# A change to a kernel

A Trainium2 kernel in raw Bass. Each change is traced through the code before it is run; then its result is given, and at the end why.

## The inputs

From the reference program:

~~~python
D_MODEL = 1024
BATCH = 1
SEQ = 256
DEPTH = 2
CTX_LEN = 256
GRID_W = 64
N_MIXERS = 4
Q_BLOCK = 128
ROPE_THETA = 10000.0
NORM_EPS = 1e-6
N_MOD = 9
D_FF = 2816
NEG_INF = -1e30
DA_QK_DIM = 64
DA_HEADS = D_MODEL // (2 * DA_QK_DIM)
DA_V_DIM = 2 * DA_QK_DIM
DA_QKV = 2 * DA_HEADS * 2 * DA_QK_DIM + DA_HEADS * DA_V_DIM
GA_HEAD_DIM = 128
GA_HEADS = D_MODEL // GA_HEAD_DIM
GA_KV_HEADS = 2
MLA_HEADS = 16
MLA_Q_RANK = 256
MLA_KV_RANK = 128
MLA_NOPE_DIM = 64
MLA_ROPE_DIM = 32
MLA_V_DIM = 64
SWA_HEAD_DIM = 64
SWA_HEADS = D_MODEL // SWA_HEAD_DIM
SWA_KV_HEADS = 2
WINDOW = 128
BAND = Q_BLOCK + 2 * WINDOW
DEPTH_2 = 1
HEAD_DIM = 64
DSA_GROUPS = ((128, 1), (512, 4), (2048, 16))
DSA_HEADS_PER_GROUP = 4
DSA_HEADS = DSA_HEADS_PER_GROUP * len(DSA_GROUPS)
MOBA_HEADS = 8
MOBA_BLOCK = 256
MOBA_TOPK = 3
MOBA_Q_CHUNK = 64
D_FF_2 = ((8 * D_MODEL // 3 + 127) // 128) * 128
DSA_WIDTH = DSA_HEADS * HEAD_DIM
MOBA_WIDTH = MOBA_HEADS * HEAD_DIM
EPS = 1e-6
NEG = -1e30
def setup_inputs(seed=0):
    out = dict(first_inputs(seed))
    for name, value in second_inputs(seed + 1).items():
        if name != "x":
            out[name + "_2"] = value
    return out
def setup_inputs(seed=0):
    import zlib
    import numpy as np
    out = dict(_drawn_inputs(seed))
    spreads = {}
    factors = {'da_subln': 4.321,
     'ga_q_norm': 8.0,
     'ga_k_norm': 8.0,
     'norm_ffn1_2': 8.0,
     'norm_mix_2': 8.0,
     'norm_ffn2_2': 23.447,
     'norm_final_2': 8.123}
    for name, (base, spread) in spreads.items():
        noise = np.random.default_rng([zlib.crc32(name.encode()), seed]).standard_normal(out[name].shape)
        drawn = base * np.exp(spread * noise) if base else spread * noise
        out[name] = __import__('jax').numpy.asarray(drawn.astype(out[name].dtype))
    for name, factor in factors.items():
        out[name] = (out[name] * factor).astype(out[name].dtype)
    return out
~~~

## The kernel

This version passes the check below. Parts that the changes do not touch are left out, as marked.

~~~python
import numpy as np
import concourse.bass as bass
import concourse.mybir as mybir
D = 1024
CH = D // 128
CTX, SEQ = 256, 256
TOK = CTX + SEQ
FULL, LAT = slice(0, TOK), slice(CTX, TOK)
DFF = 2816
FCH = DFF // 128
EPS = 1e-6
MASKED = -1e30
GRID_W = 64
THETA = 10000.0
RING = 4
TW = 1024
DA_HEADS, DA_QK = 8, 64
GA_HEADS, GA_KV, GA_DIM = 8, 2, 128
DSA_GROUPS = ((128, 1), (512, 4), (2048, 16))
DSA_HPG = 4
MOBA_HEADS, HEAD64 = 8, 64
LAMBDA_INIT = 0.2
ADA_CHUNKS = 9 * D // 512
ADA_SLOTS = 6
ADA_TILE = 2048
MODS = 9 * CH
COL = {}
# ... lines 28 to 32 left out
NCOL = _at
TAB = {"ident": 0, "rot": 128, "da_cos": 256, "da_sin": 512, "ga_cos": 768, "ga_sin": 1024}
NTAB = 1280
DIST = {("dsa", 0): 0, ("dsa", 1): 384, ("moba", 0): 1152, ("moba", 1): 1280}
NDIST = 1536
# ... lines 38 to 43 left out
    for n, (kind, tok_in, tok_out, layer, part) in enumerate(spec):
# ... lines 45 to 51 left out
def out_parts(kind):
    return [(0, 8), (8, 15), (15, 22)] if kind == "ffn" else [(0, 8)]
def mixer_plan(kind, t0):
    sets, t, idx, U = [], t0, 0, 0
    def item(what, s, g, tok, **more):
        nonlocal t, idx
        it = {"what": what, "s": s, "g": g, "tok": tok, "t": t, "idx": idx, "norm": False, "rope": False, **more}
        t, idx = t + 1, idx + 1
        return it
# ... lines 61 to 67 left out
    elif kind == "ga":
        kv = None
        for h in range(GA_HEADS):
            g = h // (GA_HEADS // GA_KV)
            items = []
            if h % (GA_HEADS // GA_KV) == 0:
                kv = [item("k", h, 0, FULL, norm=True, rope=True, par=g % 2), item("v", h, 0, FULL, par=g % 2)]
                items += kv
            items.append(item("q", h, 0, LAT, norm=True, rope=True, par=h % 2))
            sets.append({"s": h, "items": items, "q": items[-1:], "k": kv[:1], "v": kv[1:],
                         "units": [{"qt": qt, "keys": TOK, "ocol": qt * 128} for qt in (2, 3)]})
    else:
        for s in range(6):
            ng = 3 if s < 2 else 1
            items = [item(w, s, g, LAT, par=s % 2) for g in range(ng) for w in "qkv"]
# ... lines 83 to 85 left out
    for st in sets:
        st["first_unit"] = U
        for u in st["units"]:
            u.update(U=U, set=st, tiles=u["keys"] // 128)
            U += 1
        st["last_unit"] = U - 1
    order, turns, ropes, norms = [], 0, 0, 0
    def add(op, x):
        nonlocal turns, ropes, norms
        entry = [op, x, None]
        if op in ("ss", "rot", "vtr", "T", "oss"):
            entry[2] = turns
            turns += 1
        if op == "rot":
            ropes += 1
            x["rope_n"] = ropes
        if op == "ss":
            norms += 1
            x["norm_n"] = norms
        if op in ("ss", "vtr"):
            x["turn"] = entry[2]
        order.append(entry)
    def add_T(u):
        blocks = [(g, kt) for g in range(len(u["set"]["v"])) for kt in range(u["tiles"])]
        u["blocks"] = blocks
        for a in range(0, len(blocks), 4):
            add("T", (u, a, min(a + 4, len(blocks))))
        u["turn"] = turns - 1
    def preps(it):
        return [op for op, on in (("ss", it["norm"]), ("rot", it["rope"]), ("vtr", it["what"] == "v")) if on]
    for it in sets[0]["items"]:
        add("proj", it)
    for stage in range(2):
        for it in sets[0]["items"]:
            if len(preps(it)) > stage:
                add(preps(it)[stage], it)
    for s, st in enumerate(sets):
        nxt = sets[s + 1]["items"] if s + 1 < len(sets) else []
        nu = len(st["units"])
        late = []
        add("S", st["units"][0])
        for n, u in enumerate(st["units"]):
            mine = nxt[n * len(nxt) // nu:(n + 1) * len(nxt) // nu] if len(nxt) >= nu else nxt[n:n + 1]
            if kind == "ga" and len(nxt) == 3:
                mine = nxt[:2] if n == 0 else nxt[2:]
            for it in mine:
                add("proj", it)
            if n + 1 < nu:
                add("S", st["units"][n + 1])
            add_T(u)
            if n == 0 and s and kind == "da":
                add("oss", sets[s - 1])
            now, late = late, []
            for it in mine:
                p = preps(it)
                if p:
                    now.append((p[0], it))
                if len(p) > 1:
                    late.append((p[1], it))
            for op, it in now:
                add(op, it)
            add("PV", u)
        for op, it in late:
            add(op, it)
        add("O", st)
    if kind == "da":
        add("oss", sets[-1])
    return order, idx
def build(nc, A):
    F32, F32R = mybir.dt.float32, mybir.dt.float32r
    ACT, ALU, AX = mybir.ActivationFunctionType, mybir.AluOpType, mybir.AxisListType
    BLOCKS, N_TILES = sub_blocks()
    EXP_SET, SILU_SET, SIG_SET = "natural_log_exp_and_others", "silu_and_others", "sigmoid_and_others"
# ... lines 159 to 164 left out
    def region(start):
        at = [start]
        def take(name, shape, dt=F32):
            t = nc.alloc_sbuf_tensor_at(name, [128, *shape], dt, offset=at[0])
            at[0] += (int(np.prod(shape)) * 4 + 31) // 32 * 32
            return t
        return take, at
    take, _ = region(H0)
    h = take("h", [CH, TOK])
    take, _ = region(U0)
    u_hi, u_lo = take("u_hi", [CH, TOK], F32R), take("u_lo", [CH, TOK], F32R)
    take, _ = region(U0)
    y = take("y", [CH, TOK])
    take, _ = region(U0)
    final = take("final", [CH, SEQ])
    take, _ = region(GU0)
    gu_hi, gu_lo = take("gu_hi", [FCH, TOK], F32R), take("gu_lo", [FCH, TOK], F32R)
    take, _ = region(GU0)
    ada_ring = take("ada_ring", [ADA_SLOTS, ADA_TILE])
    mrow = take("mrow", [9 * D])
    take, _ = region(GU0)
# ... lines 186 to 188 left out
    q_st, k_st = take("q_st", [2, 768]), take("k_st", [2, 768])
# ... lines 190 to 196 left out
    o_hi, o_lo = take("o_hi", [CH, TOK], F32R), take("o_lo", [CH, TOK], F32R)
# ... lines 198 to 206 left out
    take, _ = region(MIX0 - (2 * SEQ + 2 * 768 + 2 * 768 + 2048) * 4)
    sig_a, sig_b, mg = take("sig_a", [2, SEQ]), take("sig_b", [2, SEQ]), take("mg", [2, SEQ])
    take, _ = region(RING0)
# ... lines 210 to 226 left out
    take, _ = region(silu_at)
# ... lines 228 to 230 left out
    psum = nc.alloc_psum_tensor("psum", [128, 8, 512], F32)
    SHARED, PVB, SSY, SSH = 3, 2, 6, 7
    ident, rot = tab[:, 0:128], tab[:, 128:256]
# ... lines 234 to 238 left out
    hi_ready, lo_ready, tile_used = sem("hi_ready"), sem("lo_ready"), sem("tile_used")
# ... lines 240 to 252 left out
    MS = {}
    for kind in ("da", "ga", "b2"):
# ... lines 255 to 261 left out
    def conds(b):
        if b["layer"] is None:
            return [(b["tok"], None)]
        both = [(slice(0, CTX), 2 * b["layer"] + 1), (LAT, 2 * b["layer"])]
        return both if b["tok"] == FULL else both[1:]
    def width(tok):
        return tok.stop - tok.start
    plans = {b["kind"]: mixer_plan(b["kind"], b["t_body"]) for b in BLOCKS if b["kind"] != "ffn"}
    def item_stage(it):
        n = width(it["tok"])
        off = it["g"] * SEQ
        if it["what"] == "v":
            return vT[:, off:off + n]
        return (q_st if it["what"] == "q" else k_st)[:, it["par"], off:off + n]
    def latents(it):
        n = width(it["tok"])
        off = it["g"] * SEQ + n - SEQ
        return (q_st if it["what"] == "q" else k_st)[:, it["par"], off:off + SEQ]
    def v_tile(it, kt):
        off = it["g"] * SEQ + kt * 128
        return v_st[:, it["par"], off:off + 128]
    def scores_of(kind, u):
        b0 = 4 + 2 * (u["U"] % 2)
        if kind == "da":
            return psum[:, b0:b0 + 2, 0:u["keys"]]
        n = u["keys"] * len(u["set"]["v"])
        return psum[:, b0:b0 + 2, :].rearrange("p a b -> p (a b)")[:, 0:n]
    def slope_col(kind, u, g):
        s = u["set"]["s"]
        n = DSA_HPG * g + 2 * s + u["j"] if s < 2 else len(DSA_GROUPS) * DSA_HPG + 2 * (s - 2) + u["j"]
        c = COL["slopes"] + n
        return col[:, c:c + 1]
    def exps_through(kind, U):
        return (2 if kind == "da" else 1) * (U + 1)
# ... lines 296 to 307 left out
        def load(src, t, slot, cols):
            sp.wait_ge(lo_ready, t + 1)
            sp.dma_start(w_raw[:, slot, 0:cols], src).then_inc(raw_landed[slot], 16)
        def load_whole(dram, t0, count):
            loops = count // RING
            with sp.Fori(0, loops) as i:
                for j in range(RING):
                    src = dram[bass.ds(i * RING + j, 1)].rearrange("o p c -> p (o c)")
                    load(src, i * RING + (t0 + j), (t0 + j) % RING, TW)
            for n in range(loops * RING, count):
                load(dram[n], t0 + n, (t0 + n) % RING, TW)
# ... lines 319 to 349 left out
    def _(pool):
        def rest(t, slot):
            pool.wait_ge(hi_ready, t + 1)
            pool.wait_ge(tile_used, t + 1)
            pool.tensor_tensor(w_lo[:, slot, :], w_raw[:, slot, :], w_hi[:, slot, :].bitcast(F32),
                               ALU.subtract).then_inc(lo_ready, 1)
        loops = N_TILES // RING
        with pool.Fori(0, loops) as i:
            for j in range(RING):
                rest(i * RING + j, j)
        for t in range(loops * RING, N_TILES):
            rest(t, t % RING)
    @block.scalar
    def _(act):
        logs = [0]
        scalar = nc.scalar
        def head(t, slot, cols=TW, i=0, per=0):
            act.wait_ge(raw_landed[slot], i * (per // RING * 16) + 16 * (t // RING + 1))
            scalar.activation(w_hi[:, slot, 0:cols], w_raw[:, slot, 0:cols], ACT.Copy).then_inc(hi_ready, 1)
        def tile_done(t, i=0, per=0):
            act.wait_ge(tile_used, i * per + (t + 1 + USED0))
        def refill(t, i=0, per=0, last=False):
            if not last:
                head(t + RING, (t + RING) % RING, TW, i, per)
        def rstd(out, ss, count, scale, ready, freed=None):
            ln = scalar.activation(out, ss, ACT.Ln, bias=eps, scale=scale)
            if freed is not None:
                ln.then_inc(freed, 1)
                act.wait_ge(freed, count)
            else:
                ln.then_inc(ln_done, 1)
                logs[0] += 1
                act.wait_ge(ln_done, logs[0])
            scalar.activation(out, out, ACT.Exp, scale=-0.5).then_inc(ready, 1)
# ... lines 384 to 443 left out
            def chunks(i, end):
                for j in range(4):
                    for p in range(len(parts)):
                        t = b["t_out"] + len(parts) * j + p
                        tile_done(t, i, per)
                        if gated and p == len(parts) - 1:
                            act.wait_ge(yacc_ready, i * 4 + (CH * n + j + 1))
                            scalar.activation(sq[:, j % 2, tok], psum[:, 4 + j % 2, tok], ACT.Square)\
                                  .then_inc(ysq_ready, 1)
                        refill(t, i, per, last=end and t + per + RING >= N_TILES)
# ... lines 454 to 461 left out
                rstd(rstd_y[:, tok], psum[:, SSY, tok], None, 1.0 / D, rstd_y_ready)
        def mixer(b):
            kind = b["kind"]
            S = MS[kind]
            order, _ = plans[kind]
            scale = {"da": DA_QK ** -0.5, "ga": GA_DIM ** -0.5, "b2": 1.0}[kind]
            normed = 0
            ss_turn = {}
            for op, x, turn in order:
                if op == "proj":
                    tile_done(x["t"])
                    src = psum[:, x["idx"] % 2, x["tok"]]
                    dst = item_stage(x)
                    if x["norm"]:
                        if x["idx"] - 2 in ss_turn:
                            act.wait_ge(S["turn_ready"], ss_turn[x["idx"] - 2] + 1)
                        ss_turn[x["idx"]] = x["turn"]
                        scalar.activation(dst, src, ACT.Copy)
                        scalar.activation(n_sq[:, x["idx"] % 2, x["tok"]], src, ACT.Square).then_inc(S["proj_evac"], 1)
                    else:
                        s = HEAD64 ** -0.5 if kind == "b2" and x["what"] == "q" else 1.0
                        scalar.activation(dst, src, ACT.Copy, scale=s).then_inc(S["proj_evac"], 1)
                    refill(x["t"])
                elif op == "ss":
                    act.wait_ge(S["turn_ready"], turn + 1)
                    if normed:
                        act.wait_ge(S["normed"], normed)
                    normed += 1
                    rstd(rs[:, x["tok"]], psum[:, SHARED, x["tok"]], turn + 1, 1.0 / GA_DIM, S["rs_ready"], S["turn_free"])
                elif op == "S":
                    U = x["U"]
# ... lines 493 to 504 left out
                elif op == "T":
                    u, a, e = x
                    act.wait_ge(S["turn_ready"], turn + 1)
                    scalar.activation(probT[:, u["U"] % 2, a * 128:e * 128], psum[:, SHARED, 0:(e - a) * 128],
                                      ACT.Copy).then_inc(S["turn_free"], 1)
                elif op == "O":
                    act.wait_ge(S["pv_ready"], x["last_unit"] + 1)
                    s = x["s"]
                    if kind == "da":
                        scalar.activation(o_sq[:, :], psum[:, PVB, :], ACT.Square).then_inc(S["osq_ready"], 1)
                    elif kind == "ga":
                        scalar.activation(o_hi[:, s, LAT], psum[:, PVB, LAT], ACT.Copy).then_inc(S["ohi_ready"], 1)
                    else:
                        for j in range(2):
                            p = slice(64 * j, 64 * j + 64)
                            last = scalar.activation(y_hi[p, s, :], psum[p, PVB, 256 * j:256 * j + 256], ACT.Copy)
                        last.then_inc(S["ohi_ready"], 1)
                elif op == "oss":
                    act.wait_ge(S["turn_ready"], turn + 1)
                    rstd(rs[:, :], psum[:, SHARED, :], turn + 1, 1.0 / 128, S["rs_ready"], S["turn_free"])
                    act.wait_ge(S["on_ready"], x["s"] + 1)
                    scalar.activation(o_hi[:, x["s"], :], o_raw[:, :], ACT.Copy).then_inc(S["ohi_ready"], 1)
        def gates(b):
            scalar.preload_act_table_set(SIG_SET)
# ... lines 529 to 551 left out
    def _(dve):
        vec = nc.vector
# ... lines 554 to 596 left out
        def norm_gain(b, m, c):
            if m is None:
                g = COL["norm2"] + b["part"] * CH + c
                return col[:, g:g + 1]
            return a_col[:, 3 * m + b["part"], c:c + 1]
# ... lines 602 to 606 left out
            def rest(c):
                dve.wait_ge(uhi_ready, CH * n + c + 1)
                full = v1 if b["layer"] is None else ufull
                vec.tensor_tensor(u_lo[:, c, tok], full[:, c % 2, tok], u_hi[:, c, tok].bitcast(F32), ALU.subtract)\
                   .then_inc(u_ready, 1)
# ... lines 612 to 636 left out
        def output(b):
# ... lines 638 to 650 left out
            with dve.Fori(0, 2) as i:
                for j in range(4):
# ... lines 653 to 659 left out
                    dve.wait_ge(yacc_ready, i * 4 + (CH * n + j + PAIR0))
                    vec.tensor_tensor(sqsum[:, tok], sqsum[:, tok], sq[:, j % 2, tok], ALU.add).then_inc(yacc_ready, 1)
            dve.wait_ge(rstd_y_ready, n + 1)
            def add(c):
                dve.wait_ge(ymul_ready, CH * n + c + 1)
                vec.tensor_tensor(h[:, c, tok], h[:, c, tok], y[:, c, tok], ALU.add).then_inc(h_ready, 1)
            dve.wait_ge(y_evac, CH * n + CH + PAIR0)
            for c in range(CH):
# ... lines 668 to 671 left out
        def mixer(b):
            kind = b["kind"]
            S = MS[kind]
            order, _ = plans[kind]
            scale = {"da": DA_QK ** -0.5, "ga": GA_DIM ** -0.5, "b2": 1.0}[kind]
            cos, sin = (tab[:, TAB[f"{kind}_{w}"]:TAB[f"{kind}_{w}"] + SEQ] if kind != "b2" else None for w in ("cos", "sin"))
            waiting = []
            t_turn = {}
            n_rs = 0
            biased = 0
            def combine(u):
                U = u["U"]
                n = u["keys"] * (len(u["set"]["v"]) if kind == "b2" else 1)
                maps = 2 if kind == "da" else 1
                dve.wait_ge(S["exp_done"], exps_through(kind, U))
                vec.reciprocal(stat[:, U % 4, 6:6 + maps], stat[:, U % 4, 4:4 + maps]).then_inc(S["recip"], 1)
                dve.wait_ge(S["recip"], U + 1)
                if U >= 2:
                    dve.wait_ge(S["turn_ready"], t_turn[U - 2] + 1)
                out = pcomb[:, U % 2, 0:n]
                if kind != "da":
                    vec.tensor_scalar(out, prob[:, U % 2, 0:n], stat[:, U % 4, 6:7], None, ALU.mult).then_inc(S["pc_ready"], 1)
                    return
                vec.tensor_tensor(stat[:, U % 4, 7:8], stat[:, U % 4, 7:8], neg_lam, ALU.mult)
                vec.tensor_scalar(prob[:, U % 2, 0:n], prob[:, U % 2, 0:n], stat[:, U % 4, 6:7], None, ALU.mult)\
                   .then_inc(S["comb_part"], 1)
                dve.wait_ge(S["comb_part"], U + 1)
                vec.scalar_tensor_tensor(out=out, in0=prob[:, U % 2, 512:512 + n], scalar=stat[:, U % 4, 7:8],
                                         in1=prob[:, U % 2, 0:n], op0=ALU.mult, op1=ALU.add).then_inc(S["pc_ready"], 1)
# ... lines 701 to 704 left out
            for op, x, turn in order:
                if op == "ss":
# ... lines 707 to 709 left out
                    vec.scalar_tensor_tensor(out=item_stage(x), in0=item_stage(x), scalar=gain, in1=rs[:, x["tok"]],
                                             op0=ALU.mult, op1=ALU.mult).then_inc(S["normed"], 1)
                elif op == "rot":
                    if x["norm"]:
                        dve.wait_ge(S["normed"], x["norm_n"])
                    dve.wait_ge(S["turn_ready"], turn + 1)
                    if x["rope_n"] > 1:
                        dve.wait_ge(S["qk_ready"], x["rope_n"] - 1)
                    vec.tensor_tensor(rope_a[:, :], latents(x), cos, ALU.mult)
                    vec.tensor_tensor(rope_b[:, :], psum[:, SHARED, 0:SEQ], sin, ALU.mult).then_inc(S["turn_free"], 1)
                    dve.wait_ge(S["turn_free"], turn + 1)
                    vec.tensor_tensor(latents(x), rope_a[:, :], rope_b[:, :], ALU.add).then_inc(S["qk_ready"], 1)
                elif op == "vtr":
                    dve.wait_ge(S["turn_ready"], turn + 1)
                    n = width(x["tok"])
                    vec.tensor_copy(v_st[:, x["par"], x["g"] * SEQ:x["g"] * SEQ + n], psum[:, SHARED, 0:n])\
                       .then_inc(S["turn_free"], 1)
                elif op == "S":
                    if waiting:
                        combine(waiting.pop())
                    waiting.append(x)
                    U = x["U"]
                    dve.wait_ge(S["s_ready"], U + 1)
                    maps = 2 if kind == "da" else 1
                    if kind == "b2":
                        if U >= 2:
                            dve.wait_ge(S["exp_done"], U - 1)
                        n, ng = x["keys"], len(x["set"]["v"])
                        d0 = DIST["dsa" if ng > 1 else "moba", x["qt"]]
                        for g in range(ng):
                            vec.scalar_tensor_tensor(out=sbias[:, U % 2, g * n:g * n + n], in0=dist[:, d0 + g * n:d0 + g * n + n],
                                                     scalar=slope_col(kind, x, g), in1=scores_of(kind, x)[:, g * n:g * n + n],
                                                     op0=ALU.mult, op1=ALU.add).then_inc(S["biased"], 1)
                        biased += ng
                        x["biased"] = biased
                        dve.wait_ge(S["biased"], biased)
                        src = sbias[:, U % 2, 0:ng * n]
                    else:
                        src = scores_of(kind, x)
                    vec.tensor_reduce(stat[:, U % 4, 0:maps], src, AX.X, ALU.max, negate=True).then_inc(S["max_part"], 1)
                    dve.wait_ge(S["max_part"], U + 1)
                    vec.tensor_scalar(stat[:, U % 4, 2:2 + maps], stat[:, U % 4, 0:maps], scale, None, ALU.mult)\
                       .then_inc(S["max_ready"], 1)
                elif op == "T":
                    u, a, e = x
                    if waiting and waiting[0] is u:
                        combine(waiting.pop())
                    t_turn[u["U"]] = u["turn"]
                elif op == "O":
                    dve.wait_ge(S["pv_ready"], x["last_unit"] + 1)
                    s = x["s"]
                    if kind == "da":
                        dve.wait_ge(S["osq_ready"], s + 1)
                        if s:
                            dve.wait_ge(S["olo_ready"], s)
                        vec.tensor_scalar(o_raw[:, :], psum[:, PVB, :], col[:, COL["subln"]:COL["subln"] + 1],
                                          1.0 - LAMBDA_INIT, ALU.mult, ALU.mult).then_inc(S["o_evac"], 1)
                        continue
                    dve.wait_ge(S["ohi_ready"], s + 1)
                    if kind == "ga":
                        vec.tensor_tensor(o_lo[:, s, LAT], psum[:, PVB, LAT], o_hi[:, s, LAT].bitcast(F32), ALU.subtract)\
                           .then_inc(S["olo_ready"], 1)
                    else:
                        for j in range(2):
                            p = slice(64 * j, 64 * j + 64)
                            last = vec.tensor_tensor(y_lo[p, s, :], psum[p, PVB, 256 * j:256 * j + 256],
                                                     y_hi[p, s, :].bitcast(F32), ALU.subtract)
                        last.then_inc(S["olo_ready"], 1)
                elif op == "oss":
                    s = x["s"]
                    dve.wait_ge(S["rs_ready"], s + 1)
                    dve.wait_ge(S["o_evac"], s + 1)
                    vec.tensor_tensor(o_raw[:, :], o_raw[:, :], rs[:, :], ALU.mult).then_inc(S["on_ready"], 1)
                    dve.wait_ge(S["ohi_ready"], s + 1)
                    vec.tensor_tensor(o_lo[:, s, :], o_raw[:, :], o_hi[:, s, :].bitcast(F32), ALU.subtract)\
                       .then_inc(S["olo_ready"], 1)
        def gates(b):
            t0 = b["t_body"] + 30
# ... lines 788 to 818 left out
    def _(pe):
        mm = nc.tensor.matmul
# ... lines 821 to 838 left out
        def blocks(slot, out, moving, ks, first=0, start=True, stop=True, ready=None):
            for n, k in enumerate(ks):
                if ready is not None:
                    pe.wait_ge(u_ready, ready + k + 1)
                w = slice((first + n) * 128, (first + n + 1) * 128)
                x_hi, x_lo = moving(k)
                mm(out, w_hi[:, slot, w], x_hi, start=start and n == 0, stop=False)
                mm(out, w_hi[:, slot, w], x_lo, start=False, stop=False)
                last = mm(out, w_lo[:, slot, w], x_hi, start=False, stop=stop and n == len(ks) - 1)
            return last
        def split(t, i=0, per=0):
            pe.wait_ge(lo_ready, i * per + (t + 1 + LO0))
            return t % RING
        def pre_norm(b):
            n, tok = b["n"], b["tok"]
            for c in range(CH):
                pe.wait_ge(hsq_ready, CH * n + c + 1)
                mm(psum[:, SSH, tok], ones[:, :], sq[:, c % 2, tok], start=c == 0, stop=c == CH - 1).then_inc(hsq_used, 1)
        def normed(tok):
            return lambda k: (u_hi[:, k, tok], u_lo[:, k, tok])
        def ffn_body(b):
            tok, t0 = b["tok"], b["t_body"]
            with pe.Fori(0, FCH // 2) as i:
                for j in range(2):
                    pe.wait_ge(g_ready, i * 2 + (FCH * b["f"] + j + 1))
                    for n in range(2):
                        t = t0 + 2 * j + n
                        blocks(split(t, i, 4), psum[:, 2 * j + n, tok], normed(tok), range(CH),
                               ready=CH * b["n"] if j + n == 0 else None).then_inc(tile_used, 1)
# ... lines 868 to 893 left out
        def mixer(b):
            kind = b["kind"]
            S = MS[kind]
# ... lines 897 to 900 left out
            def item_ready(it):
                if it["rope"]:
                    pe.wait_ge(S["qk_ready"], it["rope_n"])
                else:
                    pe.wait_ge(S["proj_evac"], it["idx"] + 1)
            def turn_wait(turn):
                if turn:
                    pe.wait_ge(S["turn_free"], turn)
            for op, x, turn in order:
                if op == "proj":
                    if x["idx"] >= 2:
                        pe.wait_ge(S["proj_evac"], x["idx"] - 1)
                    blocks(split(x["t"]), psum[:, x["idx"] % 2, x["tok"]], normed(x["tok"]), range(CH),
                           ready=CH * b["n"] if x["idx"] == 0 else None).then_inc(tile_used, 1)
                elif op == "ss":
                    pe.wait_ge(S["proj_evac"], x["idx"] + 1)
                    turn_wait(turn)
                    mm(psum[:, SHARED, x["tok"]], ones[:, :], n_sq[:, x["idx"] % 2, x["tok"]], start=True, stop=True)\
                        .then_inc(S["turn_ready"], 1)
                elif op == "rot":
                    if x["norm"]:
                        pe.wait_ge(S["normed"], x["norm_n"])
                    else:
                        pe.wait_ge(S["proj_evac"], x["idx"] + 1)
                    turn_wait(turn)
                    mm(psum[:, SHARED, 0:SEQ], rot, latents(x), start=True, stop=True).then_inc(S["turn_ready"], 1)
                elif op == "vtr":
                    pe.wait_ge(S["proj_evac"], x["idx"] + 1)
                    turn_wait(turn)
                    src = item_stage(x)
                    for kt in range(width(x["tok"]) // 128):
                        last = nc.tensor.transpose(psum[:, SHARED, kt * 128:(kt + 1) * 128],
                                                   src[:, kt * 128:(kt + 1) * 128], ident)
                    last.then_inc(S["turn_ready"], 1)
                elif op == "S":
                    U, st, n = x["U"], x["set"], x["keys"]
# ... lines 937 to 942 left out
                        biased += len(st["v"])
                        freed[U] = biased
                    elif U >= 2:
                        pe.wait_ge(S["exp_done"], exps_through(kind, U - 2))
                    out = scores_of(kind, x)
                    if kind == "ga":
                        q = q_st[:, st["q"][0]["par"], x["qt"] * 128 - CTX:x["qt"] * 128 - CTX + 128]
                        last = mm(out, q, k_st[:, st["k"][0]["par"], 0:n], start=True, stop=True)
                    elif kind == "da":
                        for m in range(2):
                            rows = slice(64 * m, 64 * m + 64)
                            q = q_st[rows, st["q"][0]["par"], x["qt"] * 128:x["qt"] * 128 + 128]
                            last = mm(out[:, m, :], q, k_st[rows, st["k"][0]["par"], 0:n], start=True, stop=True)
                    else:
                        rows = slice(64 * x["j"], 64 * x["j"] + 64)
                        for g in range(len(st["v"])):
                            q0 = g * SEQ + x["qt"] * 128
                            last = mm(out[:, g * n:g * n + n], q_st[rows, st["q"][g]["par"], q0:q0 + 128],
                                      k_st[rows, st["k"][g]["par"], g * SEQ:g * SEQ + n], start=True, stop=True)
                    last.then_inc(S["s_ready"], 1)
                elif op == "T":
                    u, a, e = x
                    pe.wait_ge(S["pc_ready"], u["U"] + 1)
                    turn_wait(turn)
                    for n in range(a, e):
                        last = nc.tensor.transpose(psum[:, SHARED, (n - a) * 128:(n - a + 1) * 128],
                                                   pcomb[:, u["U"] % 2, n * 128:(n + 1) * 128], ident)
                    last.then_inc(S["turn_ready"], 1)
                elif op == "PV":
                    st, U = x["set"], x["U"]
                    pe.wait_ge(S["turn_free"], max([x["turn"]] + [it["turn"] for it in st["v"]]) + 1)
                    if U == st["first_unit"] and st["s"]:
                        if kind == "da":
                            pe.wait_ge(S["o_evac"], st["s"])
                            pe.wait_ge(S["osq_ready"], st["s"])
                        else:
                            pe.wait_ge(S["olo_ready"], st["s"])
                    for n, (g, kt) in enumerate(x["blocks"]):
                        last = mm(psum[:, PVB, x["ocol"]:x["ocol"] + 128], v_tile(st["v"][g], kt),
                                  probT[:, U % 2, n * 128:(n + 1) * 128], start=n == 0, stop=n == len(x["blocks"]) - 1)
                    last.then_inc(S["pv_ready"], 1)
                elif op == "oss":
                    pe.wait_ge(S["osq_ready"], x["s"] + 1)
                    turn_wait(turn)
                    mm(psum[:, SHARED, :], ones[:, :], o_sq[:, :], start=True, stop=True).then_inc(S["turn_ready"], 1)
        def gates(b):
            t0 = b["t_body"] + 30
            pe.wait_ge(MS["b2"]["olo_ready"], 6)
            branch = lambda k: (y_hi[:, k, :], y_lo[:, k, :])
            with pe.Fori(0, 2) as i:
                for j in range(4):
                    bank = 4 * (j % 2)
                    pe.wait_ge(merged_ready, i * 4 + (j + 1))
                    for n in range(2):
                        t = t0 + 3 * j + n
                        blocks(split(t, i, 12), psum[:, bank + n, 0:SEQ], normed(LAT), range(CH)).then_inc(tile_used, 1)
                    slot = split(t0 + 3 * j + 2, i, 12)
                    blocks(slot, psum[:, bank + 2, 0:SEQ], branch, range(0, 2))
# ... lines 1001 to 1012 left out
def _tiles(w):
    k, m = w.shape
    return np.ascontiguousarray(w.reshape(k // 128, 128, m // 128, 128).transpose(2, 1, 0, 3).reshape(m // 128, 128, k))
def _columns(v):
    return v.reshape(-1, CH, 128).transpose(2, 0, 1).reshape(128, -1)
def _tables():
    f32 = np.float32
    ident = np.eye(128, dtype=f32)
    rot = np.zeros((128, 128), f32)
# ... lines 1022 to 1024 left out
    def rope(dim):
        n = dim // 4
        pos = np.arange(SEQ)
        freqs = (f32(THETA) ** (-np.arange(n, dtype=f32) / f32(n))).astype(f32)
        ang = np.concatenate([(pos // GRID_W).astype(f32)[:, None] * freqs, (pos % GRID_W).astype(f32)[:, None] * freqs], 1)
        ang = np.repeat(ang, 2, axis=1)
        ang = np.tile(ang, (1, 128 // dim)).T
        return [np.cos(ang).astype(f32), np.sin(ang).astype(f32)]
# ... lines 1033 to 1035 left out
    def table(ok):
        return np.where(ok, -delta, f32(MASKED) * 1e3).astype(f32)
    dsa = [table((delta >= 0) & (delta <= w) & (delta % dil == 0)) for w, dil in DSA_GROUPS]
    moba = table(delta >= 0)
    parts = []
    for qt in range(2):
        parts += [d[qt * 128:qt * 128 + 128, 0:128 * (qt + 1)] for d in dsa]
    for qt in range(2):
        parts.append(moba[qt * 128:qt * 128 + 128, 0:128 * (qt + 1)])
    dist = np.concatenate(parts, axis=1)
    def slopes(n):
        return (f32(2.0) ** (f32(-8.0) * np.arange(1, n + 1, dtype=f32) / f32(n))).astype(f32)
    sl = np.concatenate([slopes(len(DSA_GROUPS) * DSA_HPG), slopes(MOBA_HEADS)])
    return np.ascontiguousarray(tables), np.ascontiguousarray(dist), np.broadcast_to(sl, (128, 20))
def kernel(**inputs):
    import concourse.bacc as bacc
    from concourse.bass_utils import run_bass_kernel_spmd
    I = {k: np.asarray(v) for k, v in inputs.items()}
# ... lines 1054 to 1061 left out
    X = {"columns": col, "tables": tables, "dist": dist}
# ... lines 1063 to 1074 left out
    ga = _tiles(I["ga_w_in"][0])
# ... lines 1076 to 1086 left out
    for name, a in X.items():
        arrays[f"in_{name}"] = np.ascontiguousarray(a)
        A[name] = nc.dram_tensor(f"in_{name}", list(a.shape), mybir.dt.float32, kind="ExternalInput").ap()
    A["out"] = nc.dram_tensor("out", [128, CH, SEQ], mybir.dt.float32, kind="ExternalOutput").ap()
# ... lines 1091 to 1095 left out
~~~

## The check

Each version is built for the chip and then run in the instruction-level simulator with its race detector on. The run must end, and the outputs must be finite and agree with the reference within bounds. A version can fail by a data race, a semaphore race, a deadlock, NaN or inf, wrong values, a read of memory that it has not written, or a refusal by the build. The simulator fills memory that was never written with NaN and refuses most reads of bytes that still belong to an earlier tile.

## Change 1, to the kernel above

~~~diff
--- before.py
+++ after.py
@@ -73,7 +73,7 @@
             if h % (GA_HEADS // GA_KV) == 0:
                 kv = [item("k", h, 0, FULL, norm=True, rope=True, par=g % 2), item("v", h, 0, FULL, par=g % 2)]
                 items += kv
-            items.append(item("q", h, 0, LAT, norm=True, rope=True, par=h % 2))
+            items.append(item("q", h, 0, LAT, norm=True, rope=True, par=0, place=h % 3))
             sets.append({"s": h, "items": items, "q": items[-1:], "k": kv[:1], "v": kv[1:],
                          "units": [{"qt": qt, "keys": TOK, "ocol": qt * 128} for qt in (2, 3)]})
     else:
@@ -89,7 +89,7 @@
             u.update(U=U, set=st, tiles=u["keys"] // 128)
             U += 1
         st["last_unit"] = U - 1
-    order, turns, ropes, norms = [], 0, 0, 0
+    order, turns, ropes, norms, clock, pending = [], 0, 0, 0, 0, []
     def add(op, x):
         nonlocal turns, ropes, norms
         entry = [op, x, None]
@@ -106,50 +106,79 @@
             x["turn"] = entry[2]
         order.append(entry)
     def add_T(u):
-        blocks = [(g, kt) for g in range(len(u["set"]["v"])) for kt in range(u["tiles"])]
-        u["blocks"] = blocks
-        for a in range(0, len(blocks), 4):
-            add("T", (u, a, min(a + 4, len(blocks))))
+        u["blocks"] = [(g, kt) for g in range(len(u["set"]["v"])) for kt in range(u["tiles"])]
+        for a in range(0, len(u["blocks"]), 4):
+            add("T", (u, a, min(a + 4, len(u["blocks"]))))
         u["turn"] = turns - 1
-    def preps(it):
-        return [op for op, on in (("ss", it["norm"]), ("rot", it["rope"]), ("vtr", it["what"] == "v")) if on]
-    for it in sets[0]["items"]:
-        add("proj", it)
-    for stage in range(2):
-        for it in sets[0]["items"]:
-            if len(preps(it)) > stage:
-                add(preps(it)[stage], it)
-    for s, st in enumerate(sets):
-        nxt = sets[s + 1]["items"] if s + 1 < len(sets) else []
-        nu = len(st["units"])
-        late = []
-        add("S", st["units"][0])
-        for n, u in enumerate(st["units"]):
-            mine = nxt[n * len(nxt) // nu:(n + 1) * len(nxt) // nu] if len(nxt) >= nu else nxt[n:n + 1]
-            if kind == "ga" and len(nxt) == 3:
-                mine = nxt[:2] if n == 0 else nxt[2:]
-            for it in mine:
-                add("proj", it)
-            if n + 1 < nu:
-                add("S", st["units"][n + 1])
-            add_T(u)
-            if n == 0 and s and kind == "da":
-                add("oss", sets[s - 1])
-            now, late = late, []
-            for it in mine:
-                p = preps(it)
-                if p:
-                    now.append((p[0], it))
-                if len(p) > 1:
-                    late.append((p[1], it))
-            for op, it in now:
-                add(op, it)
-            add("PV", u)
-        for op, it in late:
-            add(op, it)
-        add("O", st)
-    if kind == "da":
-        add("oss", sets[-1])
+    def add_part(part):
+        nonlocal clock
+        add("proj", part)
+        clock += 1
+        it, _, k1 = part
+        if k1 == CH:
+            if it["norm"] or it["rope"] or it["what"] == "v":
+                pending.append(("ss" if it["norm"] else "rot" if it["rope"] else "vtr", it, clock + 1))
+    def prepare(n):
+        op, it, _ = pending.pop(n)
+        add(op, it)
+        if op == "ss":
+            pending.append(("rot", it, clock + 2))
+    def prepare_due():
+        for n, (_, _, due) in enumerate(pending):
+            if due <= clock:
+                prepare(n)
+                return
+    def prepare_all(of):
+        while True:
+            n = next((n for n, (_, it, _) in enumerate(pending) if any(it is o for o in of)), None)
+            if n is None:
+                return
+            prepare(n)
+    def parts(s):
+        return [(it, k, k + 2) for it in sets[s]["items"] for k in range(0, CH, 2)] if s < len(sets) else []
+    ahead = 2 if kind == "ga" else 1
+    for s in range(ahead):
+        for part in parts(s):
+            add_part(part)
+            prepare_due()
+    units = [u for st in sets for u in st["units"]]
+    LAG = 2
+    for U in range(len(units) + LAG):
+        u = units[U] if U < len(units) else None
+        old = units[U - LAG] if U >= LAG else None
+        mine = []
+        if u:
+            st = u["set"]
+            nxt, n, nu = parts(st["s"] + ahead), U - st["first_unit"], len(st["units"])
+            mine = nxt[n * len(nxt) // nu:(n + 1) * len(nxt) // nu]
+        third = -(-len(mine) // 3)
+        if old:
+            add_T(old)
+        if 1 <= U <= len(units):
+            add("C", units[U - 1])
+        for part in mine[:third]:
+            add_part(part)
+        prepare_due()
+        if u:
+            if U == st["first_unit"]:
+                prepare_all(st["q"] + st["k"])
+            add("S", u)
+        for part in mine[third:2 * third]:
+            add_part(part)
+        prepare_due()
+        if old:
+            if old["U"] == old["set"]["first_unit"]:
+                prepare_all(old["set"]["v"])
+            add("PV", old)
+            if old["U"] == old["set"]["last_unit"]:
+                add("O", old["set"])
+                if kind == "da":
+                    pending.append(("oss", old["set"], clock + 2))
+        for part in mine[2 * third:]:
+            add_part(part)
+            prepare_due()
+        prepare_due()
+    prepare_all([it for _, it, _ in pending])
     return order, idx
 def build(nc, A):
     F32, F32R = mybir.dt.float32, mybir.dt.float32r
@@ -269,13 +298,13 @@
     plans = {b["kind"]: mixer_plan(b["kind"], b["t_body"]) for b in BLOCKS if b["kind"] != "ffn"}
     def item_stage(it):
         n = width(it["tok"])
-        off = it["g"] * SEQ
+        off = it.get("place", it["g"]) * SEQ
         if it["what"] == "v":
             return vT[:, off:off + n]
         return (q_st if it["what"] == "q" else k_st)[:, it["par"], off:off + n]
     def latents(it):
         n = width(it["tok"])
-        off = it["g"] * SEQ + n - SEQ
+        off = it.get("place", it["g"]) * SEQ + n - SEQ
         return (q_st if it["what"] == "q" else k_st)[:, it["par"], off:off + SEQ]
     def v_tile(it, kt):
         off = it["g"] * SEQ + kt * 128
@@ -286,6 +315,8 @@
             return psum[:, b0:b0 + 2, 0:u["keys"]]
         n = u["keys"] * len(u["set"]["v"])
         return psum[:, b0:b0 + 2, :].rearrange("p a b -> p (a b)")[:, 0:n]
+    def pv_bank(kind, s):
+        return 5 if kind == "ga" and s % 2 else PVB
     def slope_col(kind, u, g):
         s = u["set"]["s"]
         n = DSA_HPG * g + 2 * s + u["j"] if s < 2 else len(DSA_GROUPS) * DSA_HPG + 2 * (s - 2) + u["j"]
@@ -469,6 +500,9 @@
             ss_turn = {}
             for op, x, turn in order:
                 if op == "proj":
+                    x, _, k1 = x
+                    if k1 < CH:
+                        continue
                     tile_done(x["t"])
                     src = psum[:, x["idx"] % 2, x["tok"]]
                     dst = item_stage(x)
@@ -513,7 +547,7 @@
                     if kind == "da":
                         scalar.activation(o_sq[:, :], psum[:, PVB, :], ACT.Square).then_inc(S["osq_ready"], 1)
                     elif kind == "ga":
-                        scalar.activation(o_hi[:, s, LAT], psum[:, PVB, LAT], ACT.Copy).then_inc(S["ohi_ready"], 1)
+                        scalar.activation(o_hi[:, s, LAT], psum[:, pv_bank(kind, s), LAT], ACT.Copy).then_inc(S["ohi_ready"], 1)
                     else:
                         for j in range(2):
                             p = slice(64 * j, 64 * j + 64)
@@ -675,7 +709,6 @@
             order, _ = plans[kind]
             scale = {"da": DA_QK ** -0.5, "ga": GA_DIM ** -0.5, "b2": 1.0}[kind]
             cos, sin = (tab[:, TAB[f"{kind}_{w}"]:TAB[f"{kind}_{w}"] + SEQ] if kind != "b2" else None for w in ("cos", "sin"))
-            waiting = []
             t_turn = {}
             n_rs = 0
             biased = 0
@@ -724,10 +757,9 @@
                     n = width(x["tok"])
                     vec.tensor_copy(v_st[:, x["par"], x["g"] * SEQ:x["g"] * SEQ + n], psum[:, SHARED, 0:n])\
                        .then_inc(S["turn_free"], 1)
+                elif op == "C":
+                    combine(x)
                 elif op == "S":
-                    if waiting:
-                        combine(waiting.pop())
-                    waiting.append(x)
                     U = x["U"]
                     dve.wait_ge(S["s_ready"], U + 1)
                     maps = 2 if kind == "da" else 1
@@ -751,9 +783,7 @@
                     vec.tensor_scalar(stat[:, U % 4, 2:2 + maps], stat[:, U % 4, 0:maps], scale, None, ALU.mult)\
                        .then_inc(S["max_ready"], 1)
                 elif op == "T":
-                    u, a, e = x
-                    if waiting and waiting[0] is u:
-                        combine(waiting.pop())
+                    u, _, _ = x
                     t_turn[u["U"]] = u["turn"]
                 elif op == "O":
                     dve.wait_ge(S["pv_ready"], x["last_unit"] + 1)
@@ -767,7 +797,7 @@
                         continue
                     dve.wait_ge(S["ohi_ready"], s + 1)
                     if kind == "ga":
-                        vec.tensor_tensor(o_lo[:, s, LAT], psum[:, PVB, LAT], o_hi[:, s, LAT].bitcast(F32), ALU.subtract)\
+                        vec.tensor_tensor(o_lo[:, s, LAT], psum[:, pv_bank(kind, s), LAT], o_hi[:, s, LAT].bitcast(F32), ALU.subtract)\
                            .then_inc(S["olo_ready"], 1)
                     else:
                         for j in range(2):
@@ -908,10 +938,14 @@
                     pe.wait_ge(S["turn_free"], turn)
             for op, x, turn in order:
                 if op == "proj":
-                    if x["idx"] >= 2:
+                    x, k0, k1 = x
+                    if x["idx"] >= 2 and not k0:
                         pe.wait_ge(S["proj_evac"], x["idx"] - 1)
-                    blocks(split(x["t"]), psum[:, x["idx"] % 2, x["tok"]], normed(x["tok"]), range(CH),
-                           ready=CH * b["n"] if x["idx"] == 0 else None).then_inc(tile_used, 1)
+                    slot = x["t"] % RING if k0 else split(x["t"])
+                    last = blocks(slot, psum[:, x["idx"] % 2, x["tok"]], normed(x["tok"]), range(k0, k1), first=k0,
+                                  start=k0 == 0, stop=k1 == CH, ready=CH * b["n"] if x["idx"] == 0 else None)
+                    if k1 == CH:
+                        last.then_inc(tile_used, 1)
                 elif op == "ss":
                     pe.wait_ge(S["proj_evac"], x["idx"] + 1)
                     turn_wait(turn)
@@ -946,7 +980,7 @@
                         pe.wait_ge(S["exp_done"], exps_through(kind, U - 2))
                     out = scores_of(kind, x)
                     if kind == "ga":
-                        q = q_st[:, st["q"][0]["par"], x["qt"] * 128 - CTX:x["qt"] * 128 - CTX + 128]
+                        q = latents(st["q"][0])[:, x["qt"] * 128 - CTX:x["qt"] * 128 - CTX + 128]
                         last = mm(out, q, k_st[:, st["k"][0]["par"], 0:n], start=True, stop=True)
                     elif kind == "da":
                         for m in range(2):
@@ -972,13 +1006,16 @@
                     st, U = x["set"], x["U"]
                     pe.wait_ge(S["turn_free"], max([x["turn"]] + [it["turn"] for it in st["v"]]) + 1)
                     if U == st["first_unit"] and st["s"]:
-                        if kind == "da":
+                        if kind == "ga":
+                            if st["s"] > 1:
+                                pe.wait_ge(S["olo_ready"], st["s"] - 1)
+                        elif kind == "da":
                             pe.wait_ge(S["o_evac"], st["s"])
                             pe.wait_ge(S["osq_ready"], st["s"])
                         else:
                             pe.wait_ge(S["olo_ready"], st["s"])
                     for n, (g, kt) in enumerate(x["blocks"]):
-                        last = mm(psum[:, PVB, x["ocol"]:x["ocol"] + 128], v_tile(st["v"][g], kt),
+                        last = mm(psum[:, pv_bank(kind, st["s"]), x["ocol"]:x["ocol"] + 128], v_tile(st["v"][g], kt),
                                   probT[:, U % 2, n * 128:(n + 1) * 128], start=n == 0, stop=n == len(x["blocks"]) - 1)
                     last.then_inc(S["pv_ready"], 1)
                 elif op == "oss":
~~~

### Trace

1. The hunks in order.
 - ga q item: `par=0, place=h % 3`, so q uses three 256-column places in `q_st[:, 0]`.
 - Planner: adds `clock` and `pending`; proj is split into 4 parts of 2 chunks; LAG 2; a new op "C"; O is placed after PV; `oss` goes through `pending`.
 - `item_stage`/`latents`: the offset comes from `place`.
 - `pv_bank`: bank 5 for odd ga sets.
 - ACT: proj acts only on the last part; the ga O reads `pv_bank`.
 - DVE: `waiting` is removed; `combine` runs at "C"; ga `o_lo` reads `pv_bank`.
 - PE: partial `blocks`; the ga S takes q through `latents`; the ga PV waits for `olo_ready` s-1 and writes `pv_bank`.

2. Partial projections. Does a split accumulation survive? Part (it,0,2) has start on n==0. Parts (2,4), (4,6) and (6,8) have start False, and stop comes only at k1==CH. `first=k0` gives w = (k0+n)*128 and the moving chunk is k0+n, so the weights match. Between parts PE writes banks 2 to 7, and never bank idx%2. The other proj bank is not opened in between, because items run contiguously. The Trainium skill's PSUM page says a start clears bits only in its own bank, so the sum holds. The tile slot is held because `tile_used` rises only on the last part.

3. ga places. q(h) is evacuated during set h-2 into place h%3, last used by q(h-3). ACT waits for `tile_used` from the last part. PE issued both S units of set h-3 before it, and the tensor engine page says matmuls complete in program order. Place 2 ends at column 768, the width of `q_st`. k (512 wide, no place) starts at 0 and its latents at 256. The S slice for qt=2 is 0:128 and for qt=3 is 128:256. Legal and written.

4. ga schedule by hand. Items are k0 v0 q0 q1 q2 q3 k1 v1 q4 q5 q6 q7, idx 0 to 11. Prologue: k0 ends at clock 4, ss at 5, rot at 7; v0 ends at 8, vtr at 9; q0 ends at 12, ss at 13, rot at 15; q1 ends at 16.
 - U=0: ss(q1) at 17. U=1: rot(q1) at 19.
 - U=4, 6 parts: k1 ends at 28, ss(k1) at 29. U=5: rot(k1) after 32, vtr(v1) after 34, q4 ends at 36.
 - `n_sq` reuse: idx 8 waits for ss of idx 6, issued at 29, before 36.
 - q7 ends at 48 with ss due 49. The clock then stops, but U=14 calls `prepare_all(st["q"] + st["k"])`, which adds ss then rot. Closed for q.

5. The same stop of the clock raises a question: which pending entries are not named by some `prepare_all` before they are needed? Items q, k and v are named. A `("oss", old["set"], clock + 2)` entry holds a set, and only `prepare_due` or the final `prepare_all` can take it. This concerns da alone.

6. da in the middle. The set list of da is left out; `DA_HEADS` is 8, and the argument needs only two or more sets with numbers s = 0, 1, and so on. With `ahead = 1`, set s projects `parts(s + 1)`. For s short of the last, the clock keeps moving after O(s-1) at the second unit of set s (with more than one unit), so oss(s-1) becomes due. Taking 12 parts over 4 units, O(s-1) falls at local clock 5 and its oss is due at 7, at the next unit. That is before O(s).

7. da at the last set, L (7 with eight heads). `parts(L + 1)` returns `[]`, since `s < len(sets)` is false. `mine` is empty for all its units, and `clock` is fixed from its first unit on. O(L-1) is added when PV of the last unit of set L-1 comes out, two iterations later, so at a fixed clock c. It appends oss(L-1) with due c+2. Every following `prepare_due` tests `due <= clock`, false for ever. `prepare_all(st["q"] + st["k"])` and `prepare_all(old["set"]["v"])` do not match a set by `is`. PV of the last unit comes and O(L) is added. Only then does the final `prepare_all` add oss(L-1) and oss(L).

8. The DVE stream at that tail is O(L), oss(L-1), oss(L). O(L) executes `if s: dve.wait_ge(S["olo_ready"], s)`, which for L=7 needs 7. In da the printed increment of `olo_ready` is the last instruction of DVE's own `oss`, one per set. Before O(7) the stream holds oss(0) to oss(5), so the value is 6. The seventh increment sits behind the wait on the same queue. ACT's oss(6) then stops at `act.wait_ge(S["on_ready"], 7)`, also owed by DVE. Neither can go on. The removed planner put `oss` of s-1 after the first T of set s whatever the clock, so it always came before O(s).

9. The same misplacement touches `o_sq`. ACT's O(7) writes it after `pv_ready`. PE's oss(6) reads it after `osq_ready` >= 7, which O(6) already met. Nothing orders that read and that write: a data race beside the hang, on the same cause.

10. Softmax buffers. C(U-1) waits for `exp_done` of U-1 and for T(U-3) through `t_turn[U-2]` in its own numbering; both are earlier in the list. `probT[U%2]`: PV(x-2) runs in iteration x on PE, and T(x) begins in iteration x+2, so `turn_ready` proves the old read ended. The ACT lines of S are partly left out, so the `prob` guard is not visible; `pc_ready` for U-2 is produced earlier in the list.

11. Bank 5 in ga. Scores take banks 4 and 6 with n=512. PV for set s>1 waits for `olo_ready` s-1, which covers set s-2 of equal parity, read by ACT and then DVE. Sets 0 and 1 need no wait. This holds.

12. b2. v of set 2 (par 0) ends at part 12 of set 1's units, after PV of set 0's last unit under the four-unit reading; its unit list is left out. No `oss` exists there.

13. Weighing. The da tail comes in the first mixer and stops on every schedule: DVE waits for `olo_ready` at 7 with only 6 given. The `o_sq` race arises at the same place and could be reported instead if the detector speaks before the stall is noticed. The self-wait is certain, so a deadlock is the forecast, with the race as the nearest alternative.

Verdict before the run: it deadlocks (chance of passing: 3 in 100).

### Result

The version failed with a data race.

~~~text
RaceCondition: Single-core race (core 0)
WRITE(o_sq_72) without proper synchronization with prior op READ(o_sq_72) which is PE instruction #2780, but this WRITE is only synchronized with PE instructions through #2779.
Prior Instruction I-9019 :  PE Matmult wait:S[da_turn_free]>=62 out=[dt.float32@psum_set+1536:[[4096, 128], [1, 512]]] in=[dt.float32@o_sq_72_set:[[512, 128], [1, 512]], dt.float32@ones_92_set:[[128, 128], [1, 128]]] start_tensor_calc=True stop_tensor_calc=True tile_size=(128, 128) tile_position=(0, 0)  update:S[da_turn_ready]++1
Current Instruction I-2229 : ACT Activation wait:S[da_pv_ready]>=32 out=[dt.float32@o_sq_72_set:[[512, 128], [1, 512]]] in=[dt.float32@psum_set+1024:[[4096, 128], [1, 512]], 0, 1, 0] func=ActivationFunctionType.Square  update:S[da_osq_ready]++1
~~~

## Trying a fix

Step 9 found this race, and step 7 its origin. The read is PE's oss(6) on `o_sq`; the write is ACT's O(7), whose `da_pv_ready` 32 counts eight heads of four units. Adding the pending oss before each O orders both and removes step 8's wait cycle.

~~~diff
--- before.py
+++ after.py
@@ -172,4 +172,5 @@
             add("PV", old)
             if old["U"] == old["set"]["last_unit"]:
+                prepare_all([it for what, it, _ in pending if what == "oss"])
                 add("O", old["set"])
                 if kind == "da":
~~~

ACT's oss(6) now waits for `turn_ready` of PE's read before O(7) writes `o_sq`, and DVE raises `olo_ready` to 7 before O(7) asks for it. Turn numbers follow the new list on every engine. Other kinds hold no oss, so nothing moves there. The main risk is a fault in ga or b2 that the da race hid, above all around the left-out ACT lines of S; by hand their buffers are ordered. Chance of passing: 83 in 100.

The patched version passed the check.

The run confirms that `prepare_all` on the pending `oss`, placed before `add("O", ...)`, cures the race; it was not run on a chip. No separate wait was needed. The first change's projection order, `LAG` and `pv_bank` stay. What is given up is only that an `oss` could trail the next `O`. "Four units" rests on left-out lines, though 32 fits it.

## Why change 1 failed

The deciding rule comes from the message and the code: before ACT rewrites `o_sq`, some wait that it has passed, at the write or earlier, must cover PE's read of it. `pv_ready` counts only up to the PV matmul, and the `oss` matmul came behind that in PE's order. In the kernel before the change, `oss` of s-1 came before `O` of s, and ACT's `oss` waits for `turn_ready`.

A run on a chip would fail too: the matmul could read set 7's squares, and by the code DVE waits for ever in either case.

The trace in hindsight. Steps 5 to 9 reached the cause and even the exact pair, but step 13 ranked them wrongly. It said the race "could be reported instead if the detector speaks before the stall is noticed", and called only the self-wait certain. The order was printed. DVE's `O` executes `dve.wait_ge(S["osq_ready"], s + 1)`, here 8, and that eighth increment comes from the very Square that races. Only afterwards does it reach `dve.wait_ge(S["olo_ready"], s)`. So the racing write always precedes the stall.

The race is also certain: PV of the last unit already waits for the turn that `oss` needs, and in either order the two accesses have no semaphore between them.

The deadlock of step 8 is real by the code, but no run shows it. The patched version does not have it, because DVE's `oss` of set 6 now comes before `O` of set 7. Step 13's "in the first mixer" rests on no printed line.

To carry over. When a change schedules ops by a clock that advances only with other work, check the tail where that work ends. If one misplaced op gives both a race and a hang, see whether the hanging engine first waits for an increment made by the racing access.
